# A change to a kernel

A Trainium2 kernel in raw Bass. Each change is traced through the code before it is run; then its result is given, and at the end why.

## The inputs

From the reference program:

~~~python
D_MODEL = 1024
BATCH = 1
SEQ = 1024
DEPTH = 2
CHUNK = 64
N_MIXERS = 2
EPS = 1e-6
SGU_BLOCK = 128
GMLP_HIDDEN = 2 * D_MODEL
SGU_GROUPS = 8
SGU_GROUP_DIM = GMLP_HIDDEN // SGU_GROUPS
N_HEADS = 16
HEAD_DIM = D_MODEL // N_HEADS
LEFT_CHUNKS = 8
BAND = (LEFT_CHUNKS + 1) * CHUNK
REL_MIN = -(CHUNK - 1)
REL_MAX = 128
N_REL = REL_MAX - REL_MIN + 1
D_FF = -(-(8 * D_MODEL) // (3 * 256)) * 256
N_A = (DEPTH + 1) // 2
N_B = DEPTH // 2
kernel_name = "hybrid_gmlp_chunkattn_trunk"
_drawn_inputs = setup_inputs
def setup_inputs(seed: int = 0) -> dict:
    key = jax.random.key(seed)
    ks = jax.random.split(key, 16)
    f32 = jnp.float32
    def nrm(k, shape, scale):
        return jax.random.normal(k, shape, f32) * scale
    return {
        "x": jax.random.normal(ks[0], (BATCH, SEQ, D_MODEL), f32),
        "norm_mix_g": 1.0 + nrm(ks[1], (DEPTH, D_MODEL), 0.05),
        "norm_ffn_g": 1.0 + nrm(ks[2], (DEPTH, D_MODEL), 0.05),
        "final_g": 1.0 + nrm(ks[3], (D_MODEL,), 0.05),
        "a_w_in": nrm(ks[4], (N_A, D_MODEL, 2 * GMLP_HIDDEN), D_MODEL ** -0.5),
        "a_v_gain": 1.0 + nrm(ks[5], (N_A, GMLP_HIDDEN), 0.05),
        "a_w_s": nrm(ks[6], (N_A, SGU_GROUPS, SGU_BLOCK, SGU_BLOCK), 0.5 * SGU_BLOCK ** -0.5),
        "a_b_s": 1.0 + nrm(ks[7], (N_A, SGU_GROUPS, SGU_BLOCK), 0.1),
        "a_w_out": nrm(ks[8], (N_A, GMLP_HIDDEN, D_MODEL), GMLP_HIDDEN ** -0.5),
        "b_w_qkv": nrm(ks[9], (N_B, D_MODEL, 3 * N_HEADS * HEAD_DIM), D_MODEL ** -0.5),
        "b_rel_bias": nrm(ks[10], (N_B, N_HEADS, N_REL), 0.5),
        "b_w_out": nrm(ks[11], (N_B, N_HEADS * HEAD_DIM, D_MODEL), (N_HEADS * HEAD_DIM) ** -0.5),
        "ffn_w_gate": nrm(ks[12], (DEPTH, D_MODEL, D_FF), D_MODEL ** -0.5),
        "ffn_w_up": nrm(ks[13], (DEPTH, D_MODEL, D_FF), D_MODEL ** -0.5),
        "ffn_w_down": nrm(ks[14], (DEPTH, D_FF, D_MODEL), D_FF ** -0.5),
    }
def setup_inputs(seed=0):
    import zlib
    import numpy as np
    out = dict(_drawn_inputs(seed))
    spreads = {}
    factors = {'a_v_gain': 4.039}
    for name, (base, spread) in spreads.items():
        noise = np.random.default_rng([zlib.crc32(name.encode()), seed]).standard_normal(out[name].shape)
        drawn = base * np.exp(spread * noise) if base else spread * noise
        out[name] = __import__('jax').numpy.asarray(drawn.astype(out[name].dtype))
    for name, factor in factors.items():
        out[name] = (out[name] * factor).astype(out[name].dtype)
    return out
~~~

## The kernel

This version passes the check below. Parts that the changes do not touch are left out, as marked.

~~~python
from contextlib import ExitStack
import concourse.bass as bass
from concourse import mybir
F32 = mybir.dt.float32
F32R = mybir.dt.float32r
ALU = mybir.AluOpType
ACT = mybir.ActivationFunctionType
P = 128
SEQ = 1024
D = 1024
KT = D // P
HALF = SEQ // 2
NH2 = SEQ // HALF
UNIT = 1024
CHUNK = 64
EPS = 1e-6
GMLP = 2 * D
GROUPS = 8
GDIM = GMLP // GROUPS
BLOCKS = SEQ // P
CB = GMLP // 512
HEADS = 16
HD = D // HEADS
PAIRS = HEADS // 2
LEFT = 8 * CHUNK // P
WIN = (LEFT + 1) * P
N_REL = 192
REV = WIN + P - 1
MASKED = -1e30
D_FF = 2816
CHUNKS = D_FF // (2 * P)
RAW = 2
RING = 6
U_V = CB * 4
U_G = GROUPS * 4
U_F = CHUNKS * 6
U_B = PAIRS * 4
B_V, B_G = 0, U_V
B_F1 = B_G + U_G
B_B = B_F1 + U_F
B_F2 = B_B + U_B
UNITS = B_F2 + U_F
def ge(eng, sem, value):
    if isinstance(value, int) and value <= 0:
        return
    eng.wait_ge(sem, value)
def repeat(eng, n, body):
    body(0, True, False)
    with eng.Fori(1, n - 1) as it:
        body(it, False, False)
    body(n - 1, False, True)
def trunk(nc, x_t, gains, v_gain, w_s_t, b_s, rel_rev, ident_d, w_units, out_t):
    v_scratch = nc.dram_tensor("v_scratch", [BLOCKS, P, GMLP], F32).ap()
    rel_scratch_t = nc.dram_tensor("rel_scratch", [HEADS, REV], F32)
    rel_scratch = rel_scratch_t.ap()
    with ExitStack() as ctx:
        def sb(name, shape, dt=F32, at=ctx):
            return at.enter_context(nc.sbuf_tensor(name, shape, dt))
        def sem(name):
            return ctx.enter_context(nc.semaphore(name))
        bank = [ctx.enter_context(nc.psum_tensor(f"bank{i}", [P, 512], F32)) for i in range(4)]
        scores = ctx.enter_context(nc.psum_tensor("scores", [P, 1024], F32))
        probs_t = ctx.enter_context(nc.psum_tensor("probs_t", [P, 1024], F32))
# ... lines 64 to 82 left out
        rowmax = sb("rowmax", [P, 2])
        negmax = sb("negmax", [P, 2])
# ... lines 85 to 102 left out
        q_hi = sb("q_hi", [P, SEQ], F32R)
        q_lo = sb("q_lo", [P, SEQ], F32R)
        k_hi = sb("k_hi", [P, SEQ], F32R)
        k_lo = sb("k_lo", [P, SEQ], F32R)
        vz_hi = sb("vz_hi", [P, BLOCKS, 2, P], F32R)
        vz_lo = sb("vz_lo", [P, BLOCKS, 2, P], F32R)
        bias = sb("bias", [P, 2, WIN])
        prob = [sb(f"prob{i}", [P, WIN]) for i in range(2)]
# ... lines 111 to 116 left out
        taken, step_begun = sem("taken"), sem("step_begun")
        small_in = sem("small_in")
        rel_in, rel_padded, rel_out = sem("rel_in"), sem("rel_padded"), sem("rel_out")
        x_in = [sem(f"x_in{h}") for h in range(NH2)]
        consts = sem("consts")
        raw_in = [sem(f"raw_in{i}") for i in range(RAW)]
        w_split = sem("w_split")
        v_used = sem("v_used")
        sq_done, acc_done, mean_done = sem("sq_done"), sem("acc_done"), sem("mean_done")
        std_done, rstd_done = sem("std_done"), sem("rstd_done")
        hn_full, hn_hi_done, hn_done = sem("hn_full"), sem("hn_hi_done"), sem("hn_done")
# ... lines 128 to 144 left out
        p_done, p_read = sem("p_done"), sem("p_read")
        p_hi = sem("p_hi")
        qk_done, biased, neg_done, exp_done = sem("qk_done"), sem("biased"), sem("neg_done"), sem("exp_done")
        inv_done, normed, t_done = sem("inv_done"), sem("normed"), sem("t_done")
        pt_hi_done, pt_lo_done, pv_done = sem("pt_hi_done"), sem("pt_lo_done"), sem("pv_done")
        o_hi_done, o_lo_done = sem("o_hi_done"), sem("o_lo_done")
        bias_in, bias_masked, vz_zero = sem("bias_in"), sem("bias_masked"), sem("vz_zero")
        y_full = sem("y_full")
        y_out = [sem(f"y_out{i}") for i in range(2)]
        def r32(ap):
            return ap.bitcast(F32)
        def toks(h):
            return slice(h * HALF, (h + 1) * HALF)
        NORMS = ["load", "G", "F1", "B", "F2"]
        EARLY = [5, 5, 5, KT, 5]
        def x_final(eng, n, h, k):
            before = NORMS[n]
            if before == "load":
                eng.wait_ge(x_in[h], 16)
            elif before == "B":
                eng.wait_ge(p_read, p_number(PAIRS - 1, f"out{h}", k, True) + 1)
            else:
                its = GROUPS if before == "G" else CHUNKS
                eng.wait_ge(hid[before].added, 16 * (its - 1) + 8 * h + k + 1)
        def mean_bank(n, h):
            return bank[4 + h] if NORMS[n] in ("load", "B") else bank[4 * h]
        P_BODY = 24
        def p_number(it, what, i=0, last=False):
            if isinstance(it, int) and it < 0:
                return i
            at = {"k": 0, "v": 2, "vt": 4, "out0": 6, "q": 14, "out1": 14 if last else 16}[what] + i
            return it * P_BODY + (2 + at)
        def flipped(ap):
            return ap.rearrange("p (t c) -> p t c", c=P)[:, :, ::-1]
        def tiled(ap):
            return ap.rearrange("p (t c) -> p t c", c=P)
        def p_bank(it, what, i=0, last=False):
            return bank[p_number(min(it, 0) if isinstance(it, int) else 0, what, i, last) % 3]
        def in_heads(vz, h, view=lambda ap: ap):
            return view(vz[:, 4 * h:4 * h + 4, :, :]).rearrange("p t a (b c) -> p t (a b) c", c=HD)[:, :, 0::3, :]
        def by_head(ap):
            return ap[:, :].rearrange("p (t a c) -> p t a c", t=4, a=2)
        block = ctx.enter_context(nc.Block())
        @block.sync
        def _(sp):
            def unit(u, r, split):
                ge(sp, w_split, split)
                src = w_units[u] if isinstance(u, int) else w_units[bass.ds(u, 1), :, :].rearrange("u p n -> (u p) n")
                sp.dma_start(raw[r][:, :], src).then_inc(raw_in[r], 16)
            sp.dma_start(gain[:, :, :], gains).then_inc(small_in, 16)
            sp.dma_start(vgain[:, :], v_gain).then_inc(small_in, 16)
            sp.dma_start(ident[:, :], ident_d).then_inc(small_in, 16)
            sp.dma_start(rel, rel_rev).then_inc(rel_in, 16)
            for h in range(NH2):
                sp.dma_start(x[:, :, toks(h)], x_t[:, :, toks(h)].rearrange("k p n -> p k n")).then_inc(x_in[h], 16)
            for r in range(RAW):
                unit(r, r, 0)
            sp.wait_ge(rel_padded, 3)
            sp.dma_start(rel_scratch, rel_pad).then_inc(rel_out, 16)
            with sp.Fori(1, UNITS // RAW) as j:
                for r in range(RAW):
                    unit(j * RAW + r, r, j * (2 * RAW) + (2 * r - 2 * RAW + 2))
            for h in range(NH2):
                for k in range(KT):
                    sp.wait_ge(y_full, h * KT + k + 1)
                    sp.dma_start(out_t[k][:, toks(h)], full[k % 2][:, :]).then_inc(y_out[k % 2], 16)
            for i in range(2):
                sp.wait_ge(y_out[i], 16 * KT)
        @block.gpsimd
        def _(pool):
            def split(u, r, loads, slot):
                pool.wait_ge(raw_in[r], loads)
                pool.sem_inc(taken)
                pool.tensor_scalar(w_hi[slot][:, :], raw[r][:, :], 1.0, 1.0, ALU.mult, ALU.mult).then_inc(w_split, 1)
                pool.wait_ge(w_split, u * 2 + 1)
                pool.tensor_tensor(w_lo[slot][:, :], raw[r][:, :], r32(w_hi[slot][:, :]),
                                   ALU.subtract).then_inc(w_split, 1)
            def units(base, count, per, used):
                def one(it):
                    for s in range(per):
                        used(it, s)
                        split(it * per + (base + s), (base + s) % RAW,
                              it * (16 * per // RAW) + 16 * ((base + s) // RAW + 1), s)
                one(0)
                with pool.Fori(1, count) as it:
                    one(it)
            def used_v(it, s):
                if s < 3:
                    ge(pool, v_used, it * 3 + (s - 2))
                else:
                    ge(pool, v_done, it * 8)
            def used_g(it, s):
                if isinstance(it, int):
                    pool.wait_ge(v_done, CB * BLOCKS)
                elif s < 2:
                    pool.wait_ge(hid["G"].mm, it * 4 + (s - 1))
                else:
                    pool.wait_ge(hid["G"].down, it * 16)
            def used_f(name):
                def used(it, s):
                    if not isinstance(it, int):
                        if s < 4:
                            pool.wait_ge(hid[name].mm, it * 4 + (s // 2 - 1))
                        else:
                            pool.wait_ge(hid[name].down, it * 16)
                    elif name == "F1":
                        if s < 2:
                            pool.wait_ge(hid["G"].mm, 4 * GROUPS - 1 + s)
                        else:
                            pool.wait_ge(hid["G"].down, 16 * GROUPS)
                    else:
                        pool.wait_ge(p_done, [p_number(PAIRS - 2, "out1", 7), p_number(PAIRS - 1, "k", 1),
                                              p_number(PAIRS - 1, "v", 1)][s] + 1 if s < 3
                                     else p_number(PAIRS - 1, "out1", 7, True) + 1)
                return used
            def used_b(it, s):
                if isinstance(it, int):
                    pool.wait_ge(hid["F1"].mm, 4 * CHUNKS - 1 + s // 2)
                elif s == 0:
                    pool.wait_ge(p_done, it * P_BODY + (2 - 2 * P_BODY + 24))
                else:
                    before = {1: ("k", 1), 2: ("v", 1), 3: ("q", 1)}[s]
                    pool.wait_ge(p_done, it * P_BODY + (p_number(0, *before) + 1 - P_BODY))
            units(B_V, CB, 4, used_v)
            units(B_G, GROUPS, 4, used_g)
            units(B_F1, CHUNKS, 6, used_f("F1"))
            units(B_B, PAIRS, 4, used_b)
            units(B_F2, CHUNKS, 6, used_f("F2"))
        @block.tensor
        def _(pe):
            def product(out, lhs, rhs, start, stop, signal=None):
                (lh, ll), (rh, rl) = lhs, rhs
                pe.matmul(out, lh, rh, start=start, stop=False)
                pe.matmul(out, lh, rl, start=False, stop=False)
                last = pe.matmul(out, ll, rh, start=False, stop=stop)
                if signal is not None:
                    last.then_inc(signal, 1)
            def w(slot, lo, hi):
                return w_hi[slot][:, lo:hi], w_lo[slot][:, lo:hi]
            def hn(k, sl):
                return hn_hi[:, k, sl], hn_lo[:, k, sl]
            def project(out, slot, unit, h, norm, signal=None):
                pe.wait_ge(w_split, unit * 2 + 2)
                for k in range(KT):
                    pe.wait_ge(hn_done, 16 * norm + 8 * h + k + 1)
                    product(out, w(slot, k * P, (k + 1) * P), hn(k, toks(h)), k == 0, k == KT - 1,
                            signal if k == KT - 1 else None)
            def mean(n, h):
                pe.wait_ge(acc_done, 7 * (NH2 * n + h) + 7)
                pe.matmul(mean_bank(n, h)[:, :], ones[:, :], acc[:, :], start=True, stop=True).then_inc(mean_done, 1)
            def v_block(it, first, last):
                for th in range(NH2):
                    for j in range(4):
                        pe.wait_ge(w_split, it * 8 + (2 * j + 2))
                        for kk in range(2):
                            k = 2 * j + kk
                            pe.wait_ge(hn_done, 8 * th + k + 1)
                            for t in range(4 * th, 4 * th + 4):
                                if k == 0:
                                    ge(pe, v_gelu, it * 8 + (t - 7))
                                end = t == 4 * th + 3 and kk == 1 and th == 1 and j < 3
                                product(bank[t][:, :], hn(k, slice(t * P, (t + 1) * P)), w(j, kk * 512, kk * 512 + 512),
                                        k == 0, k == KT - 1, v_done if k == KT - 1 else v_used if end else None)
            def hidden(name, u0, per, it, first, last, norm, event, hi, lo):
                s = hid[name]
                for j in range(4):
                    h, f = divmod(j, 2)
                    ge(pe, s.full, it * 4 + (j - 1))
                    event(it, h, f, s)
                    if first and j == 0:
                        mean(norm, 1)
                for h in range(NH2):
                    pe.wait_ge(v_gelu, CB * BLOCKS)
                    pe.wait_ge(s.lo, it * 4 + (2 * h + 2))
                    for n in range(KT):
                        d = 8 * h + n
                        ge(pe, s.added, it * 16 + (d - 3))
                        for f in range(2):
                            slot = per - 2 + f
                            if h == 0 and n == 0:
                                pe.wait_ge(w_split, (it * per + (u0 + slot)) * 2 + 2)
                            product(bank[4 + d % 4][:, :], w(slot, n * P, (n + 1) * P),
                                    (hi[:, f, toks(h)], lo[:, f, toks(h)]), f == 0, f == 1, s.down if f == 1 else None)
                        if last and h == 1 and n == 2:
                            mean(norm + 1, 0)
            def gmlp_event(it, h, f, s):
# ... lines 331 to 335 left out
                for t in range(4):
                    product(bank[2 * f][:, t * P:(t + 1) * P], (v_hi[:, t, ch], v_lo[:, t, ch]),
                            (ws_hi[:, :], ws_lo[:, :]), True, True, s.mm if t == 3 else None)
            def ffn_event(u0, norm):
                def event(it, h, f, s):
                    project(bank[2 * f][:, :], 2 * f, it * 6 + (u0 + 2 * f), h, norm)
                    project(bank[2 * f + 1][:, :], 2 * f + 1, it * 6 + (u0 + 2 * f + 1), h, norm, s.mm)
                return event
            def fill(it, what, i=0, last=False):
                ge(pe, p_read, p_number(it, what, i, last) - 2)
                return p_bank(it, what, i, last)
            def query_product(it, h, unit, slot):
                ge(pe, p_read, p_number(it, "q", h) - 2)
                project(p_bank(it, "q", h)[:, :], slot, unit, h, 2, p_done)
            def out_product(it, h, n, last, slot):
                out = fill(it, f"out{h}", n, last)
                product(out[:, :], w(slot, n * P, (n + 1) * P), (o_hi[:, :], o_lo[:, :]), True, True, p_done)
            def scores_of(it, s):
                i, head = divmod(s, 2)
                rows = slice(head * HD, (head + 1) * HD)
                if s == 0:
                    pe.wait_ge(p_read, p_number(it, "k", 1) + 1)
                ge(pe, biased, it * 16 + s)
                off = max(0, LEFT - i) * P
                tq = slice(i * P, (i + 1) * P)
                parts = ([(off, LEFT * P)] if off < LEFT * P else []) + [(LEFT * P, WIN)]
                for at, to in parts:
                    tk = slice((i - LEFT) * P + at, (i - LEFT) * P + to)
                    product(scores[:, at:to], (q_hi[rows, tq], q_lo[rows, tq]), (k_hi[rows, tk], k_lo[rows, tk]),
                            True, True, qk_done if to == WIN else None)
            def transpose_probs(it, s):
                i = s // 2
                pe.wait_ge(normed, it * 16 + (s + 1))
                ge(pe, pt_lo_done, it * 16 + s)
                for j in range(max(0, LEFT - i), LEFT + 1):
                    t = pe.transpose(probs_t[:, j * P:(j + 1) * P], prob[s % 2][:, j * P:(j + 1) * P], ident[:, :])
                t.then_inc(t_done, 1)
            def values(it, s):
                i, head = divmod(s, 2)
                pe.wait_ge(p_read, p_number(it, "vt", i // 4) + 1)
                pe.wait_ge(pt_lo_done, it * 16 + (s + 1))
                if s % 8 == 0:
# ... lines 378 to 385 left out
            def attention(it, first, last):
                u = it * 4 + B_B
                if first:
                    query_product(-1, 0, B_B, 0)
                    mean(2, 1)
                    query_product(-1, 1, B_B, 0)
                for h in range(NH2):
                    project(fill(it, "k", h)[:, :], 1, u + 1, h, 2, p_done)
                for m in range(19):
                    if m < 16:
                        scores_of(it, m)
                    if m < 2:
                        project(fill(it, "v", m)[:, :], 2, u + 2, m, 2, p_done)
                    if m == 2:
                        for h in range(NH2):
                            pe.wait_ge(p_read, p_number(it, "v", h) + 1)
                            out = fill(it, "vt", h)
                            for t in range(4):
                                tr = pe.transpose(out[:, t * P:(t + 1) * P], atmp[h][:, t * P:(t + 1) * P], ident[:, :])
                            tr.then_inc(p_done, 1)
                    if 0 <= m - 2 < 16:
                        transpose_probs(it, m - 2)
                    if 0 <= m - 3 < 16:
                        values(it, m - 3)
                    if m >= 11:
                        if m == 11:
                            pe.wait_ge(w_split, (u + (3 if last else 4)) * 2 + 2)
                            pe.wait_ge(o_lo_done, it * 2 + 1)
                        out_product(it, 0, m - 11, last, 3 if last else 0)
                if not last:
                    for h in range(NH2):
                        query_product(it, h, u + 3, 3)
                pe.wait_ge(o_lo_done, it * 2 + 2)
                for n in range(KT):
                    out_product(it, 1, n, last, 3 if last else 0)
                    if last and n == 2:
                        mean(3, 0)
            pe.wait_ge(small_in, 48)
            pe.wait_ge(consts, 1)
            mean(0, 0)
            mean(0, 1)
            repeat(pe, CB, v_block)
            def gmlp(it, first, last):
                hidden("G", B_G, 4, it, False, last, 0, gmlp_event, y_hi, y_lo)
            repeat(pe, GROUPS, gmlp)
            def ffn1(it, first, last):
                hidden("F1", B_F1, 6, it, first, last, 1, ffn_event(B_F1, 1), h_hi, h_lo)
            repeat(pe, CHUNKS, ffn1)
            repeat(pe, PAIRS, attention)
            pe.wait_ge(p_read, p_number(PAIRS - 1, "out1", 7, True) + 1)
            def ffn2(it, first, last):
                hidden("F2", B_F2, 6, it, first, last, 3, ffn_event(B_F2, 3), h_hi, h_lo)
            repeat(pe, CHUNKS, ffn2)
            mean(4, 1)
        @block.scalar
        def _(act):
# ... lines 442 to 454 left out
            def norm(n, h0_squares=True):
                for k in range(KT if h0_squares else 0):
                    square(n, 0, k)
                for k in range(EARLY[n]):
                    square(n, 1, k)
                std(n, 0)
                hi(n, 0)
                for k in range(EARLY[n], KT):
                    square(n, 1, k)
                std(n, 1)
                hi(n, 1)
# ... lines 466 to 523 left out
                def one(it, first, last):
                    s = hid[name]
                    for j in range(4):
                        f = j % 2
                        act.wait_ge(s.mm, it * 4 + (j + 1))
                        act.activation(atmp[f][:, :], bank[2 * f][:, :], ACT.Silu).then_inc(s.act, 1)
                        hi_of_event(s, it, j, h_hi)
                    if last:
                        norm(n)
                return one
            def load_bias(pair):
                act.dma_start(bias[:, :, :], bass.AP(rel_scratch_t, pair * (2 * REV), [[1, P], [REV, 2], [1, WIN]])
                              ).then_inc(bias_in, 16)
            def p_hi_part(it, what, i, dst, src=None, scale=1.0):
                act.wait_ge(p_done, p_number(it, what, i) + 1)
                act.activation(dst, src if src is not None else p_bank(it, what, i)[:, :], ACT.Copy,
                               scale=scale).then_inc(p_hi, 1)
            def attention(it, first, last):
                if first:
                    load_bias(0)
                    for h in range(NH2):
                        p_hi_part(-1, "q", h, flipped(q_hi[:, toks(h)]), tiled(p_bank(-1, "q", h)[:, :]), HD ** -0.5)
                for h in range(NH2):
                    p_hi_part(it, "k", h, k_hi[:, toks(h)])
                for m in range(19):
                    if m == 2:
                        for h in range(NH2):
                            p_hi_part(it, "vt", h, in_heads(vz_hi, h), by_head(p_bank(it, "vt", h)))
                    if 0 <= m - 2 < 16:
                        s = m - 2
                        off = max(0, LEFT - s // 2) * P
                        act.wait_ge(t_done, it * 16 + (s + 1))
                        ge(act, pv_done, it * 16 + (s - 1))
                        act.activation(pt_hi[s % 2][:, off:], probs_t[:, off:WIN], ACT.Copy).then_inc(pt_hi_done, 1)
                    if m < 16:
                        off = max(0, LEFT - m // 2) * P
                        act.wait_ge(neg_done, it * 16 + (m + 1))
                        act.activation(prob[m % 2][:, off:], prob[m % 2][:, off:], ACT.Exp,
                                       bias=negmax[:, m % 2:m % 2 + 1],
                                       accum_out=rowsum[:, m % 2:m % 2 + 1]).then_inc(exp_done, 1)
                    if m == 15 and not last:
                        load_bias(it + 1)
                    if m in (10, 18):
                        act.wait_ge(pv_done, it * 16 + (8 if m == 10 else 16))
                        if m == 18:
                            act.wait_ge(p_done, p_number(it, "out0", 7) + 1)
                        act.activation(flipped(o_hi[:, :]), tiled(bank[3][:, :]), ACT.Copy).then_inc(o_hi_done, 1)
                if not last:
                    for h in range(NH2):
                        p_hi_part(it, "q", h, flipped(q_hi[:, toks(h)]), tiled(p_bank(it, "q", h)[:, :]), HD ** -0.5)
                else:
                    norm(3)
            act.wait_ge(consts, 1)
            norm(0)
            act.wait_ge(hn_done, 16)
            repeat(act, CB, v_block)
            act.wait_ge(v_sum, CB)
            act.activation(rv[:, :], ssq[:, :], ACT.Sqrt, bias=eps[:, 0:1], scale=1.0 / GMLP).then_inc(rv_std, 1)
            for r in range(4):
                act.wait_ge(v_out[r], 2 * CB * 16)
# ... lines 584 to 593 left out
        def _(dve):
            def add_squares(n, h, k):
                base = 7 * (NH2 * n + h)
                dve.wait_ge(sq_done, 8 * (NH2 * n + h) + k + 1)
                ge(dve, acc_done, base + k - 1)
                dve.tensor_tensor(acc[:, :], acc[:, :], atmp[k % 2][:, :], ALU.add).then_inc(acc_done, 1)
# ... lines 600 to 617 left out
            def norm(n, add=lambda h, k: None, h0_added=False):
                for k in range(KT):
                    if not h0_added:
                        add(0, k)
                    if k:
                        add_squares(n, 0, k)
                for k in range(EARLY[n]):
                    add(1, k)
                    if k:
                        add_squares(n, 1, k)
                inverse(n, 0)
                for k in range(KT):
                    normed_tile(n, 0, k)
                for k in range(EARLY[n], KT):
                    add(1, k)
                    add_squares(n, 1, k)
                inverse(n, 1)
                for k in range(KT):
                    normed_tile(n, 1, k)
            vst = [atmp[0], atmp[1], full[0], full[1]]
            def v_block(it, first, last):
                for t in range(BLOCKS):
                    dve.wait_ge(v_gelu, it * 8 + (t + 1))
                    ge(dve, v_ssq, it * 8 + t)
                    if t == 0:
                        ge(dve, v_sum, it * 1)
                    dve.tensor_tensor_reduce(mixed[:, :], vst[t % 4][:, :], vst[t % 4][:, :], 1.0, 0.0, ALU.mult,
                                             ALU.add, ssq_part[:, t:t + 1]).then_inc(v_ssq, 1)
                dve.wait_ge(v_ssq, it * 8 + 8)
                dve.tensor_tensor(ssq[:, :], ssq[:, :], ssq_part[:, :], ALU.add).then_inc(v_sum, 1)
# ... lines 648 to 692 left out
                def one(it, first, last):
                    s = hid[name]
                    for j in range(4):
                        f = j % 2
                        dve.wait_ge(s.act, it * 4 + (j + 1))
                        split_product(s, it, j, h_lo, h_hi, atmp[f][:, :], bank[2 * f + 1][:, :])
                    all_adds(s, it, last, n)
                return one
            def p_lo_part(it, what, i, number, dst, hi_part, src=None):
                src = src if src is not None else p_bank(it, what, i)[:, :]
                dve.wait_ge(p_hi, it * 6 + (2 + number))
                dve.tensor_tensor(dst, src, hi_part, ALU.subtract).then_inc(p_read, 1)
            def query_lo(it, h):
                dve.wait_ge(p_hi, it * 6 + (2 + 5 + h))
                dve.scalar_tensor_tensor(flipped(q_lo[:, toks(h)]), tiled(p_bank(it, "q", h)[:, :]), HD ** -0.5,
                                         flipped(r32(q_hi[:, toks(h)])), ALU.mult, ALU.subtract).then_inc(p_read, 1)
            def mask_bias(it):
                dve.wait_ge(bias_in, (it + 1) * 16)
                dve.memset(bias[CHUNK:P, :, WIN - CHUNK:WIN], MASKED).then_inc(bias_masked, 1)
                dve.memset(bias[0:CHUNK, :, 0:CHUNK], MASKED).then_inc(bias_masked, 1)
            def attention(it, first, last):
                def out_add(h, n):
                    dve.wait_ge(p_done, p_number(it, f"out{h}", n, last) + 1)
                    dve.tensor_tensor(x[:, n, toks(h)], p_bank(it, f"out{h}", n, last)[:, :], x[:, n, toks(h)],
                                      ALU.add).then_inc(p_read, 1)
                if first:
                    for part in (vz_hi, vz_lo):
                        for head in range(2):
                            dve.memset(r32(part[:, :, head, (1 - head) * HD:(2 - head) * HD]), 0.0).then_inc(vz_zero, 1)
                    for h in range(NH2):
                        query_lo(-1, h)
                    mask_bias(0)
                for h in range(NH2):
                    p_lo_part(it, "k", h, 1 + h, k_lo[:, toks(h)], r32(k_hi[:, toks(h)]))
                for m in range(19):
                    if m < 16:
                        off = max(0, LEFT - m // 2) * P
                        c = slice(m % 2, m % 2 + 1)
                        dve.wait_ge(qk_done, it * 16 + (m + 1))
                        if m == 0:
                            dve.wait_ge(bias_masked, it * 2 + 2)
                        ge(dve, t_done, it * 16 + (m - 1))
                        dve.sem_inc(step_begun)
                        dve.tensor_tensor_reduce(prob[m % 2][:, off:], scores[:, off:WIN], bias[:, m % 2, off:],
                                                 1.0, -3.0e38, ALU.add, ALU.max, rowmax[:, c]).then_inc(biased, 1)
                        dve.wait_ge(biased, it * 16 + (m + 1))
                        dve.tensor_scalar(negmax[:, c], rowmax[:, c], -1.0, None, ALU.mult).then_inc(neg_done, 1)
                    if 0 <= m - 1 < 16:
                        s = m - 1
                        off = max(0, LEFT - s // 2) * P
# ... lines 743 to 745 left out
                        dve.wait_ge(inv_done, it * 16 + (s + 1))
                        dve.tensor_scalar(prob[s % 2][:, off:], prob[s % 2][:, off:], rowinv[:, c], None,
                                          ALU.mult).then_inc(normed, 1)
                    if m < 2:
                        dve.wait_ge(p_done, p_number(it, "v", m) + 1)
                        dve.tensor_copy(atmp[m][:, :], p_bank(it, "v", m)[:, :]).then_inc(p_read, 1)
                    if m == 2:
                        for h in range(NH2):
# ... lines 754 to 758 left out
                        dve.wait_ge(pt_hi_done, it * 16 + (s + 1))
                        dve.tensor_tensor(pt_lo[s % 2][:, off:], probs_t[:, off:WIN], r32(pt_hi[s % 2][:, off:]),
                                          ALU.subtract).then_inc(pt_lo_done, 1)
                    if m in (10, 18):
                        dve.wait_ge(o_hi_done, it * 2 + (1 if m == 10 else 2))
                        dve.tensor_tensor(flipped(o_lo[:, :]), tiled(bank[3][:, :]), flipped(r32(o_hi[:, :])),
                                          ALU.subtract).then_inc(o_lo_done, 1)
                    if m >= 11:
                        out_add(0, m - 11)
                if not last:
                    for h in range(NH2):
                        query_lo(it, h)
                    for n in range(KT):
                        out_add(1, n)
                    mask_bias(it + 1)
                else:
                    norm(3, out_add, h0_added=True)
            dve.memset(ones[:, :], 1.0 / D)
            dve.memset(eps[:, :], EPS)
            dve.memset(ssq[:, :], 0.0)
# ... lines 779 to 795 left out
def kernel(x, norm_mix_g, norm_ffn_g, final_g, a_w_in, a_v_gain, a_w_s, a_b_s, a_w_out, b_w_qkv, b_rel_bias,
# ... lines 797 to 807 left out
    units = np.empty((UNITS, P, UNIT), np.float32)
    at = 0
    def put(unit):
        nonlocal at
        units[at] = unit
        at += 1
# ... lines 814 to 827 left out
    for pair in range(PAIRS):
# ... lines 829 to 846 left out
    ins = [nc.dram_tensor(name + "_in", t.shape, F32, kind="ExternalInput").ap() for name, t in arrays.items()]
    out = nc.dram_tensor("out_t", (KT, P, SEQ), F32, kind="ExternalOutput").ap()
# ... lines 849 to 852 left out
~~~

## The check

Each version is built for the chip and then run in the instruction-level simulator with its race detector on. The run must end, and the outputs must be finite and agree with the reference within bounds. A version can fail by a data race, a semaphore race, a deadlock, NaN or inf, wrong values, a read of memory that it has not written, or a refusal by the build. The simulator fills memory that was never written with NaN and refuses most reads of bytes that still belong to an earlier tile.

## Change 1, to the kernel above

~~~diff
--- before.py
+++ after.py
@@ -25,6 +25,8 @@
 LEFT = 8 * CHUNK // P
 WIN = (LEFT + 1) * P
 N_REL = 192
+SHIFT = P
+SPLIT = 512 - SHIFT
 REV = WIN + P - 1
 MASKED = -1e30
 D_FF = 2816
@@ -117,7 +119,7 @@
         taken, step_begun = sem("taken"), sem("step_begun")
         small_in = sem("small_in")
         rel_in, rel_padded, rel_out = sem("rel_in"), sem("rel_padded"), sem("rel_out")
-        x_in = [sem(f"x_in{h}") for h in range(NH2)]
+        x_in = [[sem(f"x_in{h}_{k}") for k in range(KT)] for h in range(NH2)]
         consts = sem("consts")
         raw_in = [sem(f"raw_in{i}") for i in range(RAW)]
         w_split = sem("w_split")
@@ -156,30 +158,48 @@
         def toks(h):
             return slice(h * HALF, (h + 1) * HALF)
         NORMS = ["load", "G", "F1", "B", "F2"]
-        EARLY = [5, 5, 5, KT, 5]
+        EARLY = [0, 5, 5, KT, 5]
         def x_final(eng, n, h, k):
             before = NORMS[n]
             if before == "load":
-                eng.wait_ge(x_in[h], 16)
+                eng.wait_ge(x_in[h][k], 16)
             elif before == "B":
-                eng.wait_ge(p_read, p_number(PAIRS - 1, f"out{h}", k, True) + 1)
+                eng.wait_ge(p_read, p_number(PAIRS - 1, f"out{h}", k) + 1)
             else:
                 its = GROUPS if before == "G" else CHUNKS
                 eng.wait_ge(hid[before].added, 16 * (its - 1) + 8 * h + k + 1)
         def mean_bank(n, h):
             return bank[4 + h] if NORMS[n] in ("load", "B") else bank[4 * h]
-        P_BODY = 24
-        def p_number(it, what, i=0, last=False):
-            if isinstance(it, int) and it < 0:
-                return i
-            at = {"k": 0, "v": 2, "vt": 4, "out0": 6, "q": 14, "out1": 14 if last else 16}[what] + i
-            return it * P_BODY + (2 + at)
+        def out_events(name, lo, hi):
+            return [((name, n), n % 2) for n in range(lo, hi)]
+        order = {-1: [(("q", 0), 2), (("q", 1), 0)]}
+        for pair in range(PAIRS):
+            order[pair] = [(("k", 0), 0), (("k", 1), 1), (("v", 0), 2), (("v", 1), 0), (("vt", 0), 1), (("vt", 1), 2)]
+            if pair:
+                order[pair] += out_events("out1p", 0, KT)
+            if pair < PAIRS - 1:
+                order[pair] += out_events("out0", 0, 4) + [(("q", 0), 2)] + out_events("out0", 4, KT) + [(("q", 1), 2)]
+            else:
+                order[pair] += out_events("out0", 0, KT) + out_events("out1", 0, KT)
+        plan = [(pair, event, b) for pair in order for event, b in order[pair]]
+        number = {(pair, event): n for n, (pair, event, b) in enumerate(plan)}
+        before = {(pair, event): max([m for m in range(n) if plan[m][2] == b], default=-1)
+                  for n, (pair, event, b) in enumerate(plan)}
+        bank_of = {(pair, event): bank[b] for pair, event, b in plan}
+        P_BODY = len(order[1])
+        def by_pair(table, it, event):
+            if isinstance(it, int):
+                return table[it, event]
+            assert all(table[pair, event] == table[1, event] + (pair - 1) * P_BODY for pair in range(1, PAIRS - 1))
+            return it * P_BODY + (table[1, event] - P_BODY)
+        def p_number(it, what, i=0):
+            return by_pair(number, it, (what, i))
+        def p_bank(it, what, i=0):
+            return bank_of[it if isinstance(it, int) else 1, (what, i)]
         def flipped(ap):
             return ap.rearrange("p (t c) -> p t c", c=P)[:, :, ::-1]
         def tiled(ap):
             return ap.rearrange("p (t c) -> p t c", c=P)
-        def p_bank(it, what, i=0, last=False):
-            return bank[p_number(min(it, 0) if isinstance(it, int) else 0, what, i, last) % 3]
         def in_heads(vz, h, view=lambda ap: ap):
             return view(vz[:, 4 * h:4 * h + 4, :, :]).rearrange("p t a (b c) -> p t (a b) c", c=HD)[:, :, 0::3, :]
         def by_head(ap):
@@ -191,14 +211,17 @@
                 ge(sp, w_split, split)
                 src = w_units[u] if isinstance(u, int) else w_units[bass.ds(u, 1), :, :].rearrange("u p n -> (u p) n")
                 sp.dma_start(raw[r][:, :], src).then_inc(raw_in[r], 16)
+            def load_x(h):
+                for k in range(KT):
+                    sp.dma_start(x[:, k, toks(h)], x_t[k][:, toks(h)]).then_inc(x_in[h][k], 16)
+            load_x(0)
             sp.dma_start(gain[:, :, :], gains).then_inc(small_in, 16)
             sp.dma_start(vgain[:, :], v_gain).then_inc(small_in, 16)
             sp.dma_start(ident[:, :], ident_d).then_inc(small_in, 16)
             sp.dma_start(rel, rel_rev).then_inc(rel_in, 16)
-            for h in range(NH2):
-                sp.dma_start(x[:, :, toks(h)], x_t[:, :, toks(h)].rearrange("k p n -> p k n")).then_inc(x_in[h], 16)
             for r in range(RAW):
                 unit(r, r, 0)
+            load_x(1)
             sp.wait_ge(rel_padded, 3)
             sp.dma_start(rel_scratch, rel_pad).then_inc(rel_out, 16)
             with sp.Fori(1, UNITS // RAW) as j:
@@ -219,14 +242,15 @@
                 pool.wait_ge(w_split, u * 2 + 1)
                 pool.tensor_tensor(w_lo[slot][:, :], raw[r][:, :], r32(w_hi[slot][:, :]),
                                    ALU.subtract).then_inc(w_split, 1)
-            def units(base, count, per, used):
+            def units(base, count, per, used, peeled=1):
                 def one(it):
                     for s in range(per):
                         used(it, s)
                         split(it * per + (base + s), (base + s) % RAW,
                               it * (16 * per // RAW) + 16 * ((base + s) // RAW + 1), s)
-                one(0)
-                with pool.Fori(1, count) as it:
+                for it in range(peeled):
+                    one(it)
+                with pool.Fori(peeled, count) as it:
                     one(it)
             def used_v(it, s):
                 if s < 3:
@@ -253,22 +277,21 @@
                         else:
                             pool.wait_ge(hid["G"].down, 16 * GROUPS)
                     else:
-                        pool.wait_ge(p_done, [p_number(PAIRS - 2, "out1", 7), p_number(PAIRS - 1, "k", 1),
-                                              p_number(PAIRS - 1, "v", 1)][s] + 1 if s < 3
-                                     else p_number(PAIRS - 1, "out1", 7, True) + 1)
+                        pool.wait_ge(p_done, p_number(PAIRS - 1, *[("out1p", 7), ("k", 1), ("v", 1), ("out1", 7)][min(s, 3)]) + 1)
                 return used
             def used_b(it, s):
-                if isinstance(it, int):
+                if isinstance(it, int) and it == 0:
                     pool.wait_ge(hid["F1"].mm, 4 * CHUNKS - 1 + s // 2)
-                elif s == 0:
-                    pool.wait_ge(p_done, it * P_BODY + (2 - 2 * P_BODY + 24))
-                else:
-                    before = {1: ("k", 1), 2: ("v", 1), 3: ("q", 1)}[s]
-                    pool.wait_ge(p_done, it * P_BODY + (p_number(0, *before) + 1 - P_BODY))
+                elif isinstance(it, int):
+                    last = [number[-1, ("q", 1)], number[0, ("k", 1)], number[0, ("v", 1)], number[0, ("q", 1)]][s]
+                    pool.wait_ge(p_done, last + 1)
+                else:
+                    last = p_number(1, *[("out1p", 7), ("k", 1), ("v", 1), ("q", 1)][s])
+                    pool.wait_ge(p_done, it * P_BODY + (last + 1 - 2 * P_BODY))
             units(B_V, CB, 4, used_v)
             units(B_G, GROUPS, 4, used_g)
             units(B_F1, CHUNKS, 6, used_f("F1"))
-            units(B_B, PAIRS, 4, used_b)
+            units(B_B, PAIRS, 4, used_b, peeled=2)
             units(B_F2, CHUNKS, 6, used_f("F2"))
         @block.tensor
         def _(pe):
@@ -295,6 +318,8 @@
             def v_block(it, first, last):
                 for th in range(NH2):
                     for j in range(4):
+                        if first and th == 0 and j == 2:
+                            mean(0, 1)
                         pe.wait_ge(w_split, it * 8 + (2 * j + 2))
                         for kk in range(2):
                             k = 2 * j + kk
@@ -341,14 +366,20 @@
                     project(bank[2 * f][:, :], 2 * f, it * 6 + (u0 + 2 * f), h, norm)
                     project(bank[2 * f + 1][:, :], 2 * f + 1, it * 6 + (u0 + 2 * f + 1), h, norm, s.mm)
                 return event
-            def fill(it, what, i=0, last=False):
-                ge(pe, p_read, p_number(it, what, i, last) - 2)
-                return p_bank(it, what, i, last)
-            def query_product(it, h, unit, slot):
-                ge(pe, p_read, p_number(it, "q", h) - 2)
-                project(p_bank(it, "q", h)[:, :], slot, unit, h, 2, p_done)
-            def out_product(it, h, n, last, slot):
-                out = fill(it, f"out{h}", n, last)
+            def fill(it, what, i=0):
+                ge(pe, p_read, by_pair(before, it, (what, i)) + 1)
+                return p_bank(it, what, i)
+            def query_part(it, h, k, unit, slot):
+                if k == 0:
+                    fill(it, "q", h)
+                    pe.wait_ge(w_split, unit * 2 + 2)
+                pe.wait_ge(hn_done, 16 * 2 + 8 * h + k + 1)
+                product(p_bank(it, "q", h)[:, :], w(slot, k * P, (k + 1) * P), hn(k, toks(h)), k == 0, k == KT - 1,
+                        p_done if k == KT - 1 else None)
+            def out_product(it, name, n, slot):
+                out = fill(it, name, n)
+                if name == "out1p":
+                    pe.wait_ge(o_lo_done, it * 2)
                 product(out[:, :], w(slot, n * P, (n + 1) * P), (o_hi[:, :], o_lo[:, :]), True, True, p_done)
             def scores_of(it, s):
                 i, head = divmod(s, 2)
@@ -358,10 +389,10 @@
                 ge(pe, biased, it * 16 + s)
                 off = max(0, LEFT - i) * P
                 tq = slice(i * P, (i + 1) * P)
-                parts = ([(off, LEFT * P)] if off < LEFT * P else []) + [(LEFT * P, WIN)]
+                parts = ([(off, SPLIT)] if off < SPLIT else []) + [(max(off, SPLIT), WIN)]
                 for at, to in parts:
                     tk = slice((i - LEFT) * P + at, (i - LEFT) * P + to)
-                    product(scores[:, at:to], (q_hi[rows, tq], q_lo[rows, tq]), (k_hi[rows, tk], k_lo[rows, tk]),
+                    product(scores[:, SHIFT + at:SHIFT + to], (q_hi[rows, tq], q_lo[rows, tq]), (k_hi[rows, tk], k_lo[rows, tk]),
                             True, True, qk_done if to == WIN else None)
             def transpose_probs(it, s):
                 i = s // 2
@@ -386,12 +417,16 @@
             def attention(it, first, last):
                 u = it * 4 + B_B
                 if first:
-                    query_product(-1, 0, B_B, 0)
-                    mean(2, 1)
-                    query_product(-1, 1, B_B, 0)
+                    for h in range(NH2):
+                        for k in range(KT):
+                            query_part(-1, h, k, B_B, 0)
+                        if h == 0:
+                            mean(2, 1)
                 for h in range(NH2):
                     project(fill(it, "k", h)[:, :], 1, u + 1, h, 2, p_done)
                 for m in range(19):
+                    if 0 <= m - 2 < 16:
+                        transpose_probs(it, m - 2)
                     if m < 16:
                         scores_of(it, m)
                     if m < 2:
@@ -403,27 +438,29 @@
                             for t in range(4):
                                 tr = pe.transpose(out[:, t * P:(t + 1) * P], atmp[h][:, t * P:(t + 1) * P], ident[:, :])
                             tr.then_inc(p_done, 1)
-                    if 0 <= m - 2 < 16:
-                        transpose_probs(it, m - 2)
+                    if 8 <= m < 16 and not last:
+                        query_part(it, 0, m - 8, u + 3, 3)
                     if 0 <= m - 3 < 16:
                         values(it, m - 3)
+                    if 2 <= m < 10 and not first:
+                        out_product(it, "out1p", m - 2, 0)
                     if m >= 11:
                         if m == 11:
                             pe.wait_ge(w_split, (u + (3 if last else 4)) * 2 + 2)
                             pe.wait_ge(o_lo_done, it * 2 + 1)
-                        out_product(it, 0, m - 11, last, 3 if last else 0)
+                        out_product(it, "out0", m - 11, 3 if last else 0)
                 if not last:
-                    for h in range(NH2):
-                        query_product(it, h, u + 3, 3)
+                    for k in range(KT):
+                        query_part(it, 1, k, u + 3, 3)
+                    return
                 pe.wait_ge(o_lo_done, it * 2 + 2)
                 for n in range(KT):
-                    out_product(it, 1, n, last, 3 if last else 0)
-                    if last and n == 2:
+                    out_product(it, "out1", n, 3)
+                    if n == 2:
                         mean(3, 0)
             pe.wait_ge(small_in, 48)
             pe.wait_ge(consts, 1)
             mean(0, 0)
-            mean(0, 1)
             repeat(pe, CB, v_block)
             def gmlp(it, first, last):
                 hidden("G", B_G, 4, it, False, last, 0, gmlp_event, y_hi, y_lo)
@@ -432,7 +469,7 @@
                 hidden("F1", B_F1, 6, it, first, last, 1, ffn_event(B_F1, 1), h_hi, h_lo)
             repeat(pe, CHUNKS, ffn1)
             repeat(pe, PAIRS, attention)
-            pe.wait_ge(p_read, p_number(PAIRS - 1, "out1", 7, True) + 1)
+            pe.wait_ge(p_read, p_number(PAIRS - 1, "out1", 7) + 1)
             def ffn2(it, first, last):
                 hidden("F2", B_F2, 6, it, first, last, 3, ffn_event(B_F2, 3), h_hi, h_lo)
             repeat(pe, CHUNKS, ffn2)
@@ -565,12 +602,13 @@
                         load_bias(it + 1)
                     if m in (10, 18):
                         act.wait_ge(pv_done, it * 16 + (8 if m == 10 else 16))
-                        if m == 18:
-                            act.wait_ge(p_done, p_number(it, "out0", 7) + 1)
+                        if m == 18 or not first:
+                            act.wait_ge(p_done, p_number(it, "out0" if m == 18 else "out1p", 7) + 1)
                         act.activation(flipped(o_hi[:, :]), tiled(bank[3][:, :]), ACT.Copy).then_inc(o_hi_done, 1)
+                    if m == 15 and not last:
+                        p_hi_part(it, "q", 0, flipped(q_hi[:, toks(0)]), tiled(p_bank(it, "q", 0)[:, :]), HD ** -0.5)
                 if not last:
-                    for h in range(NH2):
-                        p_hi_part(it, "q", h, flipped(q_hi[:, toks(h)]), tiled(p_bank(it, "q", h)[:, :]), HD ** -0.5)
+                    p_hi_part(it, "q", 1, flipped(q_hi[:, toks(1)]), tiled(p_bank(it, "q", 1)[:, :]), HD ** -0.5)
                 else:
                     norm(3)
             act.wait_ge(consts, 1)
@@ -630,7 +668,8 @@
                     normed_tile(n, 0, k)
                 for k in range(EARLY[n], KT):
                     add(1, k)
-                    add_squares(n, 1, k)
+                    if k:
+                        add_squares(n, 1, k)
                 inverse(n, 1)
                 for k in range(KT):
                     normed_tile(n, 1, k)
@@ -711,9 +750,9 @@
                 dve.memset(bias[CHUNK:P, :, WIN - CHUNK:WIN], MASKED).then_inc(bias_masked, 1)
                 dve.memset(bias[0:CHUNK, :, 0:CHUNK], MASKED).then_inc(bias_masked, 1)
             def attention(it, first, last):
-                def out_add(h, n):
-                    dve.wait_ge(p_done, p_number(it, f"out{h}", n, last) + 1)
-                    dve.tensor_tensor(x[:, n, toks(h)], p_bank(it, f"out{h}", n, last)[:, :], x[:, n, toks(h)],
+                def out_add(name, h, n):
+                    dve.wait_ge(p_done, p_number(it, name, n) + 1)
+                    dve.tensor_tensor(x[:, n, toks(h)], p_bank(it, name, n)[:, :], x[:, n, toks(h)],
                                       ALU.add).then_inc(p_read, 1)
                 if first:
                     for part in (vz_hi, vz_lo):
@@ -725,18 +764,6 @@
                 for h in range(NH2):
                     p_lo_part(it, "k", h, 1 + h, k_lo[:, toks(h)], r32(k_hi[:, toks(h)]))
                 for m in range(19):
-                    if m < 16:
-                        off = max(0, LEFT - m // 2) * P
-                        c = slice(m % 2, m % 2 + 1)
-                        dve.wait_ge(qk_done, it * 16 + (m + 1))
-                        if m == 0:
-                            dve.wait_ge(bias_masked, it * 2 + 2)
-                        ge(dve, t_done, it * 16 + (m - 1))
-                        dve.sem_inc(step_begun)
-                        dve.tensor_tensor_reduce(prob[m % 2][:, off:], scores[:, off:WIN], bias[:, m % 2, off:],
-                                                 1.0, -3.0e38, ALU.add, ALU.max, rowmax[:, c]).then_inc(biased, 1)
-                        dve.wait_ge(biased, it * 16 + (m + 1))
-                        dve.tensor_scalar(negmax[:, c], rowmax[:, c], -1.0, None, ALU.mult).then_inc(neg_done, 1)
                     if 0 <= m - 1 < 16:
                         s = m - 1
                         off = max(0, LEFT - s // 2) * P
@@ -746,6 +773,19 @@
                         dve.wait_ge(inv_done, it * 16 + (s + 1))
                         dve.tensor_scalar(prob[s % 2][:, off:], prob[s % 2][:, off:], rowinv[:, c], None,
                                           ALU.mult).then_inc(normed, 1)
+                    if m < 16:
+                        off = max(0, LEFT - m // 2) * P
+                        c = slice(m % 2, m % 2 + 1)
+                        dve.wait_ge(qk_done, it * 16 + (m + 1))
+                        if m == 0:
+                            dve.wait_ge(bias_masked, it * 2 + 2)
+                        ge(dve, t_done, it * 16 + (m - 1))
+                        dve.sem_inc(step_begun)
+                        dve.tensor_tensor_reduce(prob[m % 2][:, off:], scores[:, SHIFT + off:SHIFT + WIN],
+                                                 bias[:, m % 2, off:], 1.0, -3.0e38, ALU.add, ALU.max,
+                                                 rowmax[:, c]).then_inc(biased, 1)
+                        dve.wait_ge(biased, it * 16 + (m + 1))
+                        dve.tensor_scalar(negmax[:, c], rowmax[:, c], -1.0, None, ALU.mult).then_inc(neg_done, 1)
                     if m < 2:
                         dve.wait_ge(p_done, p_number(it, "v", m) + 1)
                         dve.tensor_copy(atmp[m][:, :], p_bank(it, "v", m)[:, :]).then_inc(p_read, 1)
@@ -759,20 +799,21 @@
                         dve.wait_ge(pt_hi_done, it * 16 + (s + 1))
                         dve.tensor_tensor(pt_lo[s % 2][:, off:], probs_t[:, off:WIN], r32(pt_hi[s % 2][:, off:]),
                                           ALU.subtract).then_inc(pt_lo_done, 1)
+                    if m == 15 and not last:
+                        query_lo(it, 0)
+                    if 2 <= m < 10 and not first:
+                        out_add("out1p", 1, m - 2)
                     if m in (10, 18):
                         dve.wait_ge(o_hi_done, it * 2 + (1 if m == 10 else 2))
                         dve.tensor_tensor(flipped(o_lo[:, :]), tiled(bank[3][:, :]), flipped(r32(o_hi[:, :])),
                                           ALU.subtract).then_inc(o_lo_done, 1)
                     if m >= 11:
-                        out_add(0, m - 11)
+                        out_add("out0", 0, m - 11)
                 if not last:
-                    for h in range(NH2):
-                        query_lo(it, h)
-                    for n in range(KT):
-                        out_add(1, n)
                     mask_bias(it + 1)
-                else:
-                    norm(3, out_add, h0_added=True)
+                    query_lo(it, 1)
+                else:
+                    norm(3, lambda h, n: out_add("out1", 1, n), h0_added=True)
             dve.memset(ones[:, :], 1.0 / D)
             dve.memset(eps[:, :], EPS)
             dve.memset(ssq[:, :], 0.0)
~~~

### Trace

1. Hunks in order.
- Constants: SHIFT=128, SPLIT=384.
- `x_in` becomes 2×8 semaphores; SP issues one x DMA per (h, k), h=1 after the first two weight units.
- EARLY[0] goes from 5 to 0, and DVE `norm` guards its late `add_squares` with `if k`.
- `p_number`/`p_bank` are rebuilt from an explicit plan with tables `number`, `before`, `bank_of`. Event `out1p` is pair it-1's second-half output product, run inside pair it.
- Pool: `peeled`, `used_b`, `used_f`.
- PE: mean(0,1) moves into v_block, `query_part` is spread over m=8..15, `transpose_probs` precedes `scores_of`, and scores move to columns 128..767.
- ACT: q0 at m=15, and a new wait before o_hi at m=10.
- DVE: normalisation precedes the bias step, query_lo(0) sits at m=15, out1p adds at m=2..9.

2. Plan numbers. Pair -1: q0=0 (bank 2), q1=1 (bank 0). Pair 0: k 2,3; v 4,5; vt 6,7; out0 0-3 = 8-11; q0=12; out0 4-7 = 13-16; q1=17. Pair 1 starts at 18: k 18,19; v 20,21; vt 22,23; out1p 24-31; out0 0-3 = 32-35; q0=36; out0 4-7 = 37-40; q1=41. Pair 2 starts at 42, so P_BODY=24. Pair 7 starts at 162.
The assert on `before`: k0 of pair 1 follows out0 6 = 15 (18-3), and of pair 2 it follows 39 (42-3). k1 and v0 give 16/40 and 17/41. The tables are linear over pairs 1..6, so the assert holds.

3. Does PE raise p_done in that order? k0, k1; v0 at m=0, v1 at m=1; vt at m=2 before out1p 0; out1p through m=9. `query_part` signals only at k=7, which is m=15, ahead of out0 4 in that step; out0 0-3 belong to m=11..14. Then out0 4-7 and q1. It matches. The last pair has no q and ends with out1.

4. Does DVE raise p_read in that order? k; v at m=0,1; vt at m=2, then out_add("out1p") later in that step; out0 0-3; at m=15 `query_lo(it, 0)` stands above `out_add("out0", 0, 4)`; q1 after `mask_bias`. It matches. ACT p_hi order stays k,k,vt,vt,q0,q1, so offsets 1+h and 5+h hold.

5. Could q0's long accumulation in bank 2 be overwritten? From m=8 to m=15 only out1p and out0 are issued among plan events, on banks 0 and 1; values use bank 3. q0 waits for vt1's read, q1 waits for q0's p_read, which follows its p_hi. The next v0 waits for q1. No second writer.

6. Entry into pair 0: q0 lands in bank 2 and q1 in bank 0, with no p_read wait. mean(2,0) used bank 0. `pe.wait_ge(hn_done, 16 * 2 + 8 * h + k + 1)` puts the products after that norm, whose inputs follow F1's adds, and the PE itself waited `s.lo` for the event banks. k1 in bank 1 has no predecessor and is covered by the same wait.

7. Weight slot 0. Pool at it=2, s=0 replaces out_0's weights, last read by out1p of pair 1. Its wait is 2·24+(31+1-48)=32, exactly number[1, out1p 7]+1. At it=1 it waits for 2, the initial q pair; s=3 waits for 18, pair 0's q1. F2 waits on out1p 7, k1, v1, out1 7 of pair 7. A cycle? PE pair 1 at m=11 needs the it=2, s=0 unit, freed at m=9 of the same pair; q at m=8 needs the it=1, s=3 unit, freed in pair 0. None.

8. o_hi reuse. ACT at m=10 overwrites o_hi while out1p may still read it. `act.wait_ge(p_done, p_number(it, "out0" if m == 18 else "out1p", 7) + 1)` closes it for it≥1; pair 0 has no out1p. DVE writes o_lo only after o_hi_done. out1p reads wait `o_lo_done, it * 2`, both halves of the previous pair. Slot 0 was awaited by PE at the previous m=11.

9. q_hi reuse at m=15. Blocks 0..3 are read by scores 0..7. PE matmuls complete in program order, as the Trainium skill's tensor engine page says, so q0's p_done at m=15 follows those reads. q1 follows score 15. Closed.

10. Step order cycle? PE step m: transpose(m-2) needs normed(m-2), DVE step m-1 first item, which needs exp(m-2), ACT step m-2; it also needs pt_lo(m-3), DVE step m-1. That DVE step needs qk of PE step m-1, and pt_hi(m-3) from PE's transpose at m-1. Bias(m) needs t_done m-1, PE's first work in step m. At m=2, scores_of(2) needs bias(1), before the v1 copy. ACT blocked at m=15 on q0 needs PE past scores 15, which needs bias(14). At m=18 ACT needs out0 7, whose bank needs out0 5, read at m=16. No cycle; the lines around exp_done are left out.

11. Scores columns. i=0: off 512, one part (512,640) to 640..767, keys 0..127. i=1: off 384, (384,640) to 512..767, keys 0..255. i=2: (256,384) to 384..511 and (384,640) to 512..767. i≥4: 128..511 and 512..767. Each matmul stays in one 2 KiB bank, and DVE reads `scores[:, SHIFT + off:SHIFT + WIN]`, the same columns. `biased` orders reuse.

12. Start-up. With EARLY[0]=0, `add_squares(0,1,0)` is skipped and k=1 waits sq_done 10 and acc_done 7; seven adds end at 14, what mean(0,1) awaits. square's internals are left out. mean(0,1) stands before the w_split wait at j=2, so even a late rel_padded cannot close a loop through it; j=0,1 need units 0 and 1, loaded up front. It writes bank[5] (by `4 + h`) while th=0 uses banks 0..3, and th=1 waits hn_done 9, after that norm.

13. Correction to a worry about names: x_final's `before` is its own local and p_lo_part's `number` a parameter, so neither hides the tables elsewhere.

14. Tail. DVE adds out1 k and then squares; mean(3,0) follows out1 n=2, which needs only out1 0's read, done before DVE waits on the h=1 squares. No loop. bank[4] is idle after score 15, since transpose 15 waited normed.

15. Every count closes on the printed lines. The riskiest new access is o_hi at m=10, closed by the out1p wait of step 8. The forecast is a pass, with the left-out norm helpers as residual risk.

Verdict before the run: it passes the check (chance of passing: 86 in 100).

### Result

The version passed the check.

## Why change 1 passed

A near version failed with a data race:

~~~text
RaceCondition: Single-core race (core 0)
READ(atmp0) without proper synchronization with prior op WRITE(atmp0) which is Activation instruction #20, but this READ is only synchronized with Activation instructions through #18.
Prior Instruction I-7164 : ACT Activation wait:S[acc_done]>=7 out=[dt.float32@atmp0_set:[[512, 128], [1, 512]]] in=[dt.float32@x_set+2560:[[8192, 128], [1, 512]], 0, 1, 0] func=ActivationFunctionType.Square  update:S[sq_done]++1
Current Instruction I-8415 : DVE TensorTensor wait:S[acc_done]>=6 out=[dt.float32@acc_set:[[512, 128], [1, 512]]] in=[dt.float32@acc_set:[[512, 128], [1, 512]], dt.float32@atmp0_set:[[512, 128], [1, 512]]] op=AluOpType.add  update:S[acc_done]++1
~~~

From that version to this one:

~~~diff
--- before.py
+++ after.py
@@ -669,5 +669,6 @@
                 for k in range(EARLY[n], KT):
                     add(1, k)
-                    add_squares(n, 1, k)
+                    if k:
+                        add_squares(n, 1, k)
                 inverse(n, 1)
                 for k in range(KT):
~~~

The easiest place to break was the start-up norm. `EARLY = [0, 5, 5, KT, 5]` moves tile 0 of half 1 into the late loop, where no tile 0 had gone before: with 5 or `KT`, that loop began past 0 or was empty. The `if k:` placed before the late `add_squares(n, 1, k)` keeps it right.

The code's rule is seven adds per half: `base = 7 * (NH2 * n + h)`, and `mean` waits for `acc_done` at `7 * (NH2 * n + h) + 7`. Tile 0 gets no add; how its square reaches `acc` is in lines left out.

The near version lacks the guard. For n=0, h=1, k=0 the base is 7, so the extra add waits for `sq_done` 9 and `acc_done` 6. The message shows that DVE add with `S[acc_done]>=6`, reading `atmp0`. The Activation write it races with reads `x_set+2560`; counted in elements, 2·1024+512 is tile 2 of half 1, which also uses `atmp[0]`. That Square waits only for `acc_done` 7, and the add is synchronized with Activation through #18, not #20. With the guard the first add is k=1, waiting for `sq_done` 10 and `acc_done` 7.

On a chip. No chip run of this version is shown, and a pass in the simulator leaves that open.

The trace in hindsight. The forecast was right. Step 12 decided it: it saw that `add_squares(0,1,0)` is skipped, and recounted that k=1 waits for `sq_done` 10 and `acc_done` 7, with seven adds ending at 14. 

Steps 12 and 14 rest partly on left-out lines: the body of `square`, and which memory `bank[4]` and `bank[5]` name, since only four banks are printed in the list. Step 10 also marked the lines around `exp_done` as left out. The pass settles these doubts for the simulator: no race in the first norm, no cycle from the reordered attention steps, and no conflict on those banks.

To carry over. When a loop bound changes so that a later loop now starts at tile 0, check whether that loop carries the first-tile guard of its twin, and recount its adds against the semaphore base and the consumer's wait.
